# A change to a kernel

A Trainium2 kernel in raw Bass. Each change is traced through the code before it is run; then its result is given, and at the end why.

## The inputs

From the reference program:

~~~python
D_MODEL = 1024
BATCH = 1
SEQ = 1024
DEPTH = 1
DEC_BATCH = 8
DEC_SEQ = 16
PAST_LEN = 1024
CHUNK = 64
A_PAST_CHUNKS = 8
A_BAND = A_PAST_CHUNKS + 1
A_REACH = A_PAST_CHUNKS * CHUNK
N_HEADS_A = 8
HEAD_DIM_A = 64
WIDTH_A = N_HEADS_A * HEAD_DIM_A
REL_CLIP = 128
N_HEADS_B = 4
HEAD_DIM_B = 128
WIDTH_B = N_HEADS_B * HEAD_DIM_B
CONV_W = 4
B_CONV_DIM = 3 * WIDTH_B
N_HEADS_X = 4
HEAD_DIM_X = D_MODEL // N_HEADS_X
N_MEM = 256
D_FF = 2816
EPS = 1e-6
OFF_A = 0
OFF_B = OFF_A + 3 * WIDTH_A
OFF_Z = OFF_B + B_CONV_DIM
OFF_BETA = OFF_Z + WIDTH_B
OFF_DECAY = OFF_BETA + N_HEADS_B
OFF_GATE = OFF_DECAY + N_HEADS_B
N_IN = OFF_GATE + 2 * D_MODEL
kernel_name = 'hybrid_stream_band_attn_gated_delta_step'
~~~

The reference program's inputs, by name, type and shape:

~~~text
x_prompt: float32 [1, 1024, 1024]
x_sample: float32 [8, 16, 1024]
cache_a_k: float32 [1, 8, 512, 8, 64]
cache_a_v: float32 [1, 8, 512, 8, 64]
state_b_conv: float32 [1, 8, 3, 1536]
state_b_s: float32 [1, 8, 4, 128, 128]
cache_mem_k: float32 [1, 8, 256, 4, 256]
cache_mem_v: float32 [1, 8, 256, 4, 256]
mem_prompt: float32 [1, 256, 1024]
ffn1_norm: float32 [1, 1024]
ffn1_w_gate: float32 [1, 1024, 2816]
ffn1_w_up: float32 [1, 1024, 2816]
ffn1_w_down: float32 [1, 2816, 1024]
mix_norm: float32 [1, 1024]
w_in: float32 [1, 1024, 5640]
a_rel_bias: float32 [1, 8, 257]
b_conv_w: float32 [1, 4, 1536]
b_a_log: float32 [1, 4]
b_dt_bias: float32 [1, 4]
b_out_norm: float32 [1, 128]
w_branch_a: float32 [1, 512, 1024]
w_branch_b: float32 [1, 512, 1024]
w_mix_out: float32 [1, 1024, 1024]
xattn_norm: float32 [1, 1024]
mem_norm: float32 [1, 1024]
xattn_wq: float32 [1, 1024, 1024]
xattn_wk: float32 [1, 1024, 1024]
xattn_wv: float32 [1, 1024, 1024]
xattn_wo: float32 [1, 1024, 1024]
ffn2_norm: float32 [1, 1024]
ffn2_w_gate: float32 [1, 1024, 2816]
ffn2_w_up: float32 [1, 1024, 2816]
ffn2_w_down: float32 [1, 2816, 1024]
final_norm: float32 [1024]
~~~

## The kernel

This version passes the check below. Parts that the changes do not touch are left out, as marked.

~~~python
from contextlib import ExitStack
import numpy as np
import concourse.bass as bass
from concourse import mybir
F32 = mybir.dt.float32
F32R = mybir.dt.float32r
ALU = mybir.AluOpType
ACT = mybir.ActivationFunctionType
AX_X = mybir.AxisListType.X
P = 128
D = 1024
KD = D // P
SEQ = 1024
DB, DS = 8, 16
T = SEQ + DB * DS
NT_TILES = T // P
THIRD = T // 3
FF = 2816
NFF = FF // P
HA, DHA, REACH, REL = 8, 64, 512, 128
HB, DHB, CW = 4, 128, 4
HX, DHX, NMEM = 4, 256, 256
WIN = REACH + P
NBIAS = WIN + P
PADP, PADS = SEQ + CW - 1, DS + CW - 1
PADDED = PADP + DB * PADS
# ... lines 27 to 33 left out
        self.sem = ctx.enter_context(nc.semaphore(name))
        self.base = 0
    def at(self, k):
        return self.base + k
# ... lines 38 to 43 left out
    at = same.index(j)
    return (0, same[at - 1]) if at else (1, same[-1])
def load_units(sp, k, first, turns, turn, at_turn=None, then=None):
    def one(i, j):
        back, last = last_use(j, turn)
        if not (isinstance(i, int) and i < back):
            sp.wait_ge(k.unit_split.sem, k.unit_split.at(turn * i + (last + 1 - turn * back)))
        sp.dma_start(k.w_raw[slot(j, turn)][:, :], k.units[turn * i + (first + j)])\
            .then_inc(k.raw_landed[slot(j, turn)].sem, 16)
# ... lines 53 to 64 left out
def split_units(pool, k, turns, jobs, norm=None):
    turn = len(jobs)
    def one(i, j):
        s, same = slot(j, turn), sharing(j, turn)
        back, last = last_use(j, turn)
        if not (isinstance(i, int) and i < back):
            pool.wait_ge(k.dense_done.sem, k.dense_done.at(jobs[-1] * i + (jobs[last] - jobs[-1] * back)))
# ... lines 72 to 74 left out
        pool.wait_ge(k.unit_hi.sem, k.unit_hi.at(turn * i + (j + 1)))
# ... lines 76 to 85 left out
def product(pe, out, tiles, n0, n1):
    last = len(tiles) - 1
# ... lines 88 to 98 left out
class Filler:
    PIECES = 3 * KD
    def __init__(self, main, units, plan, ahead=0):
        self.main, self.units, self.plan, self.ahead = main, units, plan, ahead
# ... lines 103 to 106 left out
    def products(self, k, pe, i, place, xh, xl):
        turn, per_turn = self.main + self.units, 3 * (self.main + self.units)
        first = sum(self.plan[:place])
        for m in range(first, first + self.plan[place]):
            g, r = 3 * self.main + m // self.PIECES, m % self.PIECES
            u, n, part, c = g // 3, g % 3, r // KD, r % KD
            if r == 0:
                if n == 0:
                    pe.wait_ge(k.unit_split.sem, k.unit_split.at(turn * i + (turn * self.ahead + u + 1)))
                pe.wait_ge(k.evacuated.sem, k.evacuated.at(per_turn * i + (per_turn * self.ahead + g + 1)))
# ... lines 117 to 126 left out
def ffn_phase(nc, k, name, norm, x, xh, xl, work, bias_rows=None):
# ... lines 128 to 133 left out
    with nc.Block() as block:
        @block.sync
        def _(sp):
            load_units(sp, k, k.next_unit, turns, 6)
# ... lines 138 to 141 left out
        def _(pe):
            if norm:
                norm.tensor(pe)
            with pe.Fori(0, turns) as i:
# ... lines 146 to 179 left out
        def _(act):
# ... lines 181 to 186 left out
            with act.Fori(0, turns) as i:
                for c in range(2):
                    for n in range(3):
# ... lines 190 to 192 left out
                        act.activation(gate[:, n, :], k.ps[g % NPS][:, 0:THIRD], ACT.Silu)\
# ... lines 194 to 197 left out
        def _(dve):
# ... lines 199 to 202 left out
            with dve.Fori(0, turns) as i:
                for c in range(2):
                    for n in range(3):
# ... lines 206 to 211 left out
                        dve.tensor_tensor(hid[:, j % 2, :], up, gate[:, n, :], ALU.mult).then_inc(k.hid_made.sem, 1)
                        dve.tensor_tensor(h_hi[:, c, cols], up, gate[:, n, :], ALU.mult)\
# ... lines 214 to 219 left out
                for n in range(3):
                    for d in range(KD):
                        dve.wait_ge(k.dense_done.sem, k.dense_done.at(JOBS * i + (g + 1)))
                        xs = x[:, d, n * THIRD:(n + 1) * THIRD]
                        dve.scalar_tensor_tensor(out=xs, in0=k.ps[g % NPS][:, 0:THIRD], scalar=0.5, in1=xs,
                                                 op0=ALU.mult, op1=ALU.add).then_inc(k.x_added.sem, 1)
# ... lines 226 to 240 left out
class Norm:
# ... lines 242 to 275 left out
    def scale(self, dve, n):
# ... lines 277 to 283 left out
        for c in range(KD):
            mm = dve.scalar_tensor_tensor(out=self.tmp[:, b, c, :], in0=self.x[:, c, self.cols(n)],
                                          scalar=self.gains[:, c:c + 1], in1=self.rinv[:, b, :], op0=ALU.mult, op1=ALU.mult)
# ... lines 287 to 332 left out
def last_norm_phase(nc, k, norm):
    with nc.Block() as block:
# ... lines 335 to 344 left out
        def _(sp):
            for n in range(norm.nb):
                sp.wait_ge(norm.s.nscaled.sem, norm.s.nscaled.at(2 * n + 2))
                sp.dma_start(norm.out[:, :, norm.cols(n)], norm.tmp[:, n % 2]).then_inc(norm.s.nout[n % 2].sem, 16)
            for b in range(2):
                sp.wait_ge(norm.s.nout[b].sem, norm.s.nout[b].at(16 * len(range(b, norm.nb, 2))))
    norm.done()
class Core:
    def __init__(self, nc, ctx):
        self.nc, self.ctx, self.tokens, self.next_unit = nc, ctx, [], 0
        at = (nc.sbuf_base + 63) // 64 * 64
# ... lines 356 to 418 left out
        self.vw_ready = self.counter("vw_ready")
        self.o_done = self.counter("o_done")
        self.s_loaded = self.counter("s_loaded")
        self.wz_ready = self.counter("wz_ready")
        self.v8_ready = self.counter("v8_ready")
        self.pad_ready = self.counter("pad_ready")
        self.silued = self.counter("silued")
        self.convolved = self.counter("convolved")
# ... lines 427 to 429 left out
        self.s_final = self.counter("s_final")
        self.o_scaled = self.counter("o_scaled")
        self.o_normed = self.counter("o_normed")
        self.pad_landed = [self.counter(f"pad_landed{c}") for c in range(3)]
        self.z_landed, self.stash_clear = self.counter("z_landed"), self.counter("stash_clear")
        self.gate_sigmoid = self.counter("gate_sigmoid")
        self.third_landed = [self.counter(f"third_landed{b}") for b in range(2)]
# ... lines 437 to 442 stand in the diff
        self.s_decayed = self.counter("s_decayed")
        self.pre_split, self.pre_third = self.counter("pre_split"), self.counter("pre_third")
        self.pre_copied = self.counter("pre_copied")
# ... lines 446 to 449 left out
        self.kv_done, self.s_out, self.yb_stored = (self.counter("kv_done", 1), self.counter("s_out", 48),
                                                    self.counter("yb_stored", 16))
    def counter(self, name, tokens=0):
        s = Counter(self.nc, self.ctx, name)
        if tokens:
            self.tokens.append((s, tokens))
        return s
# ... lines 457 to 473 left out
def attention_phase(nc, k, make_norm, decay, xh, xl, x, x_to, work):
    at = [work]
# ... lines 476 to 480 left out
    vns = sb("a_vns", [DS, DB, P])
    at[0] = work + 4 * KD * T
    q, kt, vt = sb("a_q", [P, T]), sb("a_k", [P, T]), sb("a_v", [P, T])
    qbd = sb("a_qbd", [P, DB, 32])
    bias, bias_s = sb("a_bias", [P, 2, WIN]), sb("a_bias_s", [P, REACH + DS])
# ... lines 486 to 491 left out
    PAIRS, STEPS, ND = HA // 2, 18, 2
# ... lines 493 to 502 left out
    with nc.Block() as block:
        @block.sync
        def _(sp):
            decay.load(sp)
            def store_x():
                for c in range(KD):
                    sp.dma_start(x_to[c], x[:, c, :]).then_inc(k.loaded.sem, 16)
            load_units(sp, k, k.next_unit, PAIRS, 7, then=store_x)
# ... lines 511 to 514 left out
        def _(pe):
            def scores(i, s):
# ... lines 517 to 528 left out
                for b in range(4):
# ... lines 530 to 532 left out
                    mm = pe.matmul(psS[32 * b:32 * b + 32, REACH:REACH + DS], qbd[:, st, :],
                                   kt[:, SEQ + DS * st:SEQ + DS * (st + 1)], start=True, stop=True,
                                   tile_position=(0, 32 * b))
                mm.then_inc(k.scored.sem, 1)
            def turn_probs(i, s):
# ... lines 538 to 544 left out
                if s >= 16:
                    mm = pe.transpose(psT[0:DS, 4 * P:5 * P], sc[:, b, REACH:REACH + DS], k.ident[:, :])
                mm.then_inc(k.turned.sem, 1)
            def values(i, s):
# ... lines 549 to 562 left out
                for c in range(4):
# ... lines 564 to 567 left out
                    mm = pe.matmul(out, vns[0:DS, st, :], pt[0:DS, b, 4, 32 * c:32 * c + 32], start=False, stop=True)
# ... lines 569 to 573 left out
            with pe.Fori(0, PAIRS) as i:
# ... lines 575 to 587 left out
                for b in range(DB):
                    mm = pe.transpose(psS[0:DS, b * P:(b + 1) * P], vt[:, SEQ + DS * b:SEQ + DS * (b + 1)], k.ident[:, :])
# ... lines 590 to 606 left out
        def _(act):
            def evacuate(i, g):
                act.wait_ge(k.dense_done.sem, k.dense_done.at(DONE * i + (g + 1)))
                u, n = g // 3 - 3, g % 3
                row, src = stash[:, u % 2, :], k.ps[g % ND]
                if n == 0:
                    act.wait_ge(k.kv_slot[u % 2].sem, k.kv_slot[u % 2].at(32 * i + (16 * (u // 2) + 32)))
                if u == 3:
                    act.activation(row[:, n * THIRD:(n + 1) * THIRD], src[:, 0:THIRD], ACT.Copy)\
                        .then_inc(k.evacuated.sem, 1)
                elif n < 2:
                    act.activation(row[:, CW - 1 + n * THIRD:CW - 1 + (n + 1) * THIRD], src[:, 0:THIRD], ACT.Copy)\
                        .then_inc(k.evacuated.sem, 1)
                else:
                    act.activation(row[:, CW - 1 + 2 * THIRD:PADP], src[:, 0:THIRD - P], ACT.Copy)
                    act.activation(row[:, PADP:].rearrange("p (b c) -> p b c", c=PADS)[:, :, CW - 1:],
                                   src[:, THIRD - P:THIRD].rearrange("p (b c) -> p b c", c=DS), ACT.Copy)\
# ... lines 624 to 630 left out
            with act.Fori(0, PAIRS) as i:
                act.wait_ge(k.valued.sem, k.valued.at(STEPS * i + 1))
                loads = []
                for h in range(2):
                    loads.append((bias[:, h, :], shifted[2 * i + h][:, 0:WIN]))
                    for b in range(4):
                        r = 32 * b + 16 * h
                        loads.append((bias_s[r:r + 16, :], shifted[2 * i + h][0:16, 0:REACH + DS]))
                for dst, src in loads:
                    act.dma_start(dst, src).then_inc(k.a_loaded.sem, 16)
                for g in range(9):
# ... lines 642 to 644 left out
                    dst = (q, kt, vt)[g // 3][:, (g % 3) * THIRD:(g % 3 + 1) * THIRD]
                    act.activation(dst, k.ps[g % ND][:, 0:THIRD], ACT.Copy,
                                   scale=DHA ** -0.5 if g < 3 else 1.0).then_inc(k.evacuated.sem, 1)
                    if g == 5:
                        act.wait_ge(norm.s.nscaled.sem, norm.s.nscaled.at(2 * norm.nb))
                        act.wait_ge(k.loaded.sem, k.loaded.at(16 * KD))
                        for dst, src in ((kc[:], k.k_cache[i]), (vc[:], k.v_cache[i])):
                            act.dma_start(dst, src).then_inc(k.a_loaded.sem, 16)
# ... lines 653 to 658 left out
                act.activation(vns[:].rearrange("p t c -> p (t c)"), psS[0:DS, :], ACT.Copy).then_inc(k.vn_ready.sem, 1)
                def exps(s):
                    act.wait_ge(k.maxed.sem, k.maxed.at(STEPS * i + (s + 1)))
                    n = window(s // 2)[1] * P if s < 16 else REACH + DS
# ... lines 663 to 665 left out
                def copy_turned(s):
# ... lines 667 to 671 left out
                    if s >= 16:
                        act.activation(pt[0:DS, b, 4, :], psT[0:DS, 4 * P:5 * P], ACT.Copy)
                    act.activation(pt[:, b, 0:n, :].rearrange("p t c -> p (t c)"), psT[:, 0:n * P], ACT.Copy)\
                        .then_inc(k.pt_ready.sem, 1)
                def copy_o(s):
# ... lines 677 to 685 left out
                    for h in range(2):
                        hp = slice(64 * h, 64 * h + 64)
                        c0 = SEQ + 64 * (s - 16)
# ... lines 689 to 712 left out
        def _(dve):
# ... lines 714 to 721 left out
            with dve.Fori(0, PAIRS) as i:
                dve.wait_ge(k.evacuated.sem, k.evacuated.at(DONE * i + (3 + ND)))
                for h in range(2):
                    hp = slice(64 * h, 64 * h + 64)
                    dve.tensor_copy(qbd[hp, :, 16 * h:16 * h + 16], q[hp, SEQ:T].rearrange("p (b c) -> p b c", c=DS))\
# ... lines 727 to 733 left out
                def logits(s):
# ... lines 735 to 738 left out
                    if s < 16:
                        n = window(s // 2)[1] * P
                        add = bias[:, s % 2, WIN - n:WIN]
                    else:
                        n, add = REACH + DS, bias_s[:, :]
                    dve.tensor_tensor(sc[:, b, 0:n], psS[:, 0:n], add, ALU.add).then_inc(k.biased.sem, 1)
# ... lines 745 to 747 left out
                def normalise(s):
                    b = s % 2
                    n = window(s // 2)[1] * P if s < 16 else REACH + DS
# ... lines 751 to 753 left out
                    dve.tensor_scalar(sc[:, b, 0:n], sc[:, b, 0:n], rinv[:, b:b + 1], None, ALU.mult)\
# ... lines 755 to 775 left out
def delta_constants():
    j, i = np.arange(P)[:, None], np.arange(P)[None, :]
    same = j // DS == i // DS
    out = [j <= i, (j <= i) & same, np.where(j <= i, 0, NEG), np.where((j <= i) & same, 0, NEG), same]
    for level in range(7):
        half = 1 << level
# ... lines 782 to 788 stand in the diff
        at = [SBUF_END - 4 * (NM * P + DB) - 3 * 4 * KD * 8 - 32 * 3 - 736 - 3 * 160]
        def sb(name, shape, dt=F32):
            t = nc.alloc_sbuf_tensor_at(name, shape, dt, offset=at[0])
# ... lines 792 to 802 left out
        self.rate, self.dtb, self.gn = sb("b_rate", [P, HB]), sb("b_dtb", [P, HB]), sb("b_gn", [P, 1])
        self.per = sb("b_per", [P, HB, 5, NT_TILES])
        self.t1, self.t2, self.t3 = (sb(n, [P, HB, NT_TILES]) for n in ("b_t1", "b_t2", "b_t3"))
        self.banks, self.raw, self.sums = (k.ps[7], k.ps[2], k.ps[3]), k.ps[7][:, 400:], k.ps[3]
    def load(self, sp):
        k = self.k
        for dst, src in ((self.consts[:], k.b_consts), (self.w8[:], k.w_beta_decay),
                         (self.rate[:], k.a_log.partition_broadcast(P)), (self.dtb[:], k.dt_bias.partition_broadcast(P)),
                         (self.gn[:], k.b_gain)):
            sp.dma_start(dst, src).then_inc(k.b_loaded.sem, 16)
# ... lines 813 to 824 left out
    def block_sums(self, pe):
        k = self.k
        pe.wait_ge(k.pre.sem, k.pre.at(8))
        for dst, m16, m in ((0, self.upto16, self.upto), (64, self.same16, k.ones[:, :])):
            pe.matmul(self.sums[:, dst:dst + 32], m, self.t1[:, :, 0:8], start=True, stop=True)
            mm = pe.matmul(self.sums[:, dst + 32:dst + 36], m16, self.t1[:, :, 8:9], start=True, stop=True)
# ... lines 831 to 848 left out
    def both(self, off):
        return self.raw[:, 0:8 * NT_TILES].rearrange("p (t c) -> p c t", c=8)[:, off:off + HB, :]
# ... lines 851 to 862 left out
    def vector_before(self, dve):
        k, t1, t2, t3 = self.k, self.t1, self.t2, self.t3
        wide = [P, HB, NT_TILES]
        dve.wait_ge(k.pre_pe.sem, k.pre_pe.at(1))
        dve.tensor_scalar(t2[:], self.both(0), -1.0, None, ALU.mult).then_inc(k.pre.sem, 1)
        dve.tensor_tensor(t1[:], self.both(HB), self.dtb[:, :].unsqueeze(2).to_broadcast(wide), ALU.add)\
            .then_inc(k.pre.sem, 1)
        dve.wait_ge(k.pre.sem, k.pre.at(2))
        dve.tensor_scalar(t3[:], t1[:], -1.0, None, ALU.mult).then_inc(k.pre.sem, 1)
# ... lines 872 to 874 left out
        dve.tensor_scalar(t2[:], t2[:], 1.0, None, ALU.add).then_inc(k.pre.sem, 1)
# ... lines 876 to 878 left out
        dve.scalar_tensor_tensor(out=t1[:], in0=t1[:], scalar=0.0, in1=t3[:], op0=ALU.max, op1=ALU.add)\
            .then_inc(k.pre.sem, 1)
        dve.wait_ge(k.pre.sem, k.pre.at(7))
        dve.scalar_tensor_tensor(out=t1[:], in0=t1[:], scalar=-1.0, in1=self.rate[:, :].unsqueeze(2).to_broadcast(wide),
                                 op0=ALU.mult, op1=ALU.mult).then_inc(k.pre.sem, 1)
    def vector_behind(self, dve):
        k, t1, t2, t3, per = self.k, self.t1, self.t2, self.t3, self.per
        dve.wait_ge(k.pre_pe.sem, k.pre_pe.at(2))
        gc8, gc1 = self.sums[:, 0:32].rearrange("p (h t) -> p h t", h=HB), self.sums[:, 32:36].unsqueeze(2)
        gl8, gl1 = self.sums[:, 64:96].rearrange("p (h t) -> p h t", h=HB), self.sums[:, 96:100].unsqueeze(2)
        dve.tensor_copy(t2[:, :, 0:8], gc8).then_inc(k.pre.sem, 1)
        dve.tensor_copy(t2[:, :, 8:9], gc1).then_inc(k.pre.sem, 1)
        dve.tensor_scalar(per[:, :, 3, 0:8], gc8, -1.0, None, ALU.mult)
        dve.tensor_scalar(per[:, :, 3, 8:9], gc1, -1.0, None, ALU.mult).then_inc(k.pre.sem, 1)
        dve.wait_ge(k.pre.sem, k.pre.at(11))
        dve.tensor_tensor(t3[:, :, 0:8], gl8, per[:, :, 3, 0:8], ALU.add)
        dve.tensor_tensor(t3[:, :, 8:9], gl1, per[:, :, 3, 8:9], ALU.add).then_inc(k.pre.sem, 1)
        dve.wait_ge(k.pre_act.sem, k.pre_act.at(6))
        dve.tensor_tensor(per[:, :, 1, :], per[:, :, 0, :], t2[:], ALU.mult)
# ... lines 898 to 907 left out
def delta_phase(nc, k, decay, xh, xl, work):
    at = [work]
# ... lines 910 to 918 left out
    pad = sb("b_pad", [P, 3, PADDED])
    X, Y, P1 = (alias(n, [P, T], pad_at + 4 * T * m) for m, n in enumerate(("b_X", "b_Y", "b_P1")))
    yq_at = at[0]
    y = sb("b_y", [P, 3, T])
    yq, yk, yv = y[:, 0, :], y[:, 1, :], y[:, 2, :]
# ... lines 924 to 929 stand in the diff
    NT = sb("b_NT", [P, T])
    u = alias("b_u", [P, T], at[0] - 4 * T)
    intra = sb("b_intra", [P, T])
    S = sb("b_S", [P, 2, P])
    Sb, v8 = sb("b_Sb", [P, DB, P]), sb("b_v8", [P, DB, P])
    wz = sb("b_wz", [P, DB * (P + DS)])[:]
# ... lines 936 to 938 left out
    cst, cout = sb("b_cst", [P, 3, DB, CW - 1]), sb("b_cout", [P, 3, (DB + 1) * (CW - 1)])
    cw = sb("b_cw", [P, 3, CW])
    stash = sb("b_stash", [P, 2, THIRD])
    sh = sb("b_sh", [P, 5, NT_TILES])
    assert at[0] <= decay.offset
    ND = 2
    LV = 18
    PLAN = [PLAN_START] + [PLAN_NORM] * 6 + [PLAN_GROUP] * 3 + [PLAN_BEFORE] + [PLAN_LEVEL] * LV + [PLAN_STEP] * 8
# ... lines 947 to 955 left out
    with nc.Block() as block:
        @block.sync
        def _(sp):
# ... lines 959 to 964 stand in the diff
        @block.gpsimd
        def _(pool):
            split_units(pool, k, HB, (3, 6, 9, 12))
# ... lines 968 to 979 left out
        def _(pe):
            with pe.Fori(0, HB) as i:
# ... lines 982 to 991 left out
                for g in range(3):
# ... lines 993 to 1012 left out
                    for t in tiles:
                        mm = pe.transpose(k.ps[7][:, tile(t % 3)], yv[:, tile(t)], k.ident[:, :])
# ... lines 1015 to 1038 left out
                for g in range(3):
# ... lines 1040 to 1042 left out
                    for t in range(3 * g, 3 * g + 3):
                        pe.matmul(k.ps[2][:, tile(t % 3)], kbe[:, tile(t)], Y[:, tile(t)], start=True, stop=True)
                    for t in range(3 * g, 3 * g + 3):
                        mm = pe.matmul(k.ps[3][:, tile(t % 3)], Y[:, tile(t)], vb[:, tile(t)], start=True, stop=True)
# ... lines 1047 to 1049 left out
                for t in range(8):
# ... lines 1051 to 1056 left out
                    pe.wait_ge(k.qg_ready.sem, k.qg_ready.at(3 * i + (t // 3 + 1)))
                    pe.matmul(bank(6, t)[:, 0:P], s, yq[:, tile(t)], start=True, stop=False)
                    pe.wait_ge(k.vw_ready.sem, k.vw_ready.at(9 * i + (t + 1)))
                    pe.matmul(bank(4, t)[:, 0:P], kd[:, tile(t)], vw[:, t % 2, :], start=True, stop=True)\
# ... lines 1061 to 1067 stand in the diff
                    mm = pe.matmul(k.ps[2][:, 0:P], wz[:, tile(b)], Sb[:, b, :], start=(b == 0), stop=(b == DB - 1))
                mm.then_inc(k.ws_done.sem, 1)
                pe.wait_ge(k.o_copied.sem, k.o_copied.at(9 * i + 7))
                pe.wait_ge(k.vw_ready.sem, k.vw_ready.at(9 * i + 9))
                pe.matmul(k.ps[6][:, 0:P], vw[:, 0, :], intra[:, tile(8)], start=True, stop=False,
                          skip_group_check=True)
                for b in range(DB):
                    c = slice(b * DS, (b + 1) * DS)
                    mm = pe.matmul(k.ps[6][:, c], Sb[:, b, :], yq[:, SEQ + b * DS:SEQ + (b + 1) * DS],
                                   start=False, stop=(b == DB - 1), skip_group_check=True)
                mm.then_inc(k.o_done.sem, 1)
                pe.wait_ge(k.v8_ready.sem, k.v8_ready.at(i + 1))
# ... lines 1080 to 1082 left out
                mm.then_inc(k.kv_done.sem, 1)
# ... lines 1084 to 1091 left out
        def _(act):
            def evacuate(i, place):
                for g in filler.finished(place):
# ... lines 1095 to 1097 left out
                    act.activation(stash[:, b, :], k.ps[g % ND][:, 0:THIRD], ACT.Copy).then_inc(k.evacuated.sem, 1)
                    act.wait_ge(k.evacuated.sem, k.evacuated.at(12 * i + (g + 1 + ND)))
                    act.dma_start(k.gate_dram[4 * i + g // 3][:, third(g % 3)], stash[:, b, :])\
# ... lines 1101 to 1109 stand in the diff
                act.dma_start(z[:, :], k.proj_dram[4 * i + 3][:, 0:T]).then_inc(k.z_landed.sem, 16)
# ... lines 1111 to 1117 stand in the diff
                act.wait_ge(k.silued.sem, k.silued.at(4 * i + 4))
                def square(r, src):
                    if r >= 2:
                        act.wait_ge(k.sq_summed.sem, k.sq_summed.at(9 * i + (r - 1)))
                    act.activation(sq[:, r % 2, :], src, ACT.Square).then_inc(k.squared.sem, 1)
                def root(r, scale):
# ... lines 1124 to 1126 left out
                    elif r == 8:
                        act.wait_ge(k.o_normed.sem, k.o_normed.at(3 * i + 1))
# ... lines 1129 to 1162 left out
                for t in range(9):
                    act.wait_ge(k.o_done.sem, k.o_done.at(9 * i + (t + 1)))
# ... lines 1165 to 1172 left out
                        square(6 + g, oT[:, third(g)])
                    if g >= 1:
                        root(6 + g - 1, 1.0 / DHB)
# ... lines 1176 to 1219 stand in the diff
                    dve.scalar_tensor_tensor(out=a, in0=a, scalar=DHB ** -0.5 if r < 3 else 1.0, in1=rr[:, r % 2, :],
                                             op0=ALU.mult, op1=ALU.mult).then_inc(k.l2_done.sem, 1)
                for g in range(3):
                    dve.wait_ge(k.eg_ready.sem, k.eg_ready.at(3 * i + (g + 1)))
                    for t in range(3 * g, 3 * g + 3):
                        m = dve.scalar_tensor_tensor(out=DT[:, tile(t)], in0=k.ps[2][:, tile(t % 3)],
                                                     scalar=sh[:, 3, t:t + 1], in1=future if t < 8 else future16,
                                                     op0=ALU.add, op1=ALU.add)
# ... lines 1228 to 1230 left out
                    dve.tensor_tensor(intra[:, third(g)], k.ps[5][:, 0:THIRD], DT[:, third(g)], ALU.mult)
                    dve.tensor_tensor(NT[:, third(g)], k.ps[4][:, 0:THIRD], DT[:, third(g)], ALU.mult)\
                        .then_inc(k.nt_made.sem, 1)
                    dve.tensor_tensor(yq[:, third(g)], yq[:, third(g)], eg[:, third(g)], ALU.mult)\
                        .then_inc(k.qg_ready.sem, 1)
                    dve.wait_ge(k.nt_made.sem, k.nt_made.at(3 * i + (g + 1)))
                    dve.tensor_tensor(NT[:, third(g)], k.ps[3][:, 0:THIRD], NT[:, third(g)], ALU.mult)\
                        .then_inc(k.decayed.sem, 1)
                    dve.wait_ge(k.kv_turned.sem, k.kv_turned.at(3 * i + (g + 1)))
                    for dst, src, n in ((kbe, 6, 1), (kd, 6, 2), (vb, 7, 0)):
                        m = dve.tensor_tensor(by_tile(dst[:, third(g)]), by_tile(k.ps[src][:, 0:THIRD]),
                                              sh[:, n, 3 * g:3 * g + 3].unsqueeze(2).to_broadcast([P, 3, P]), ALU.mult)
# ... lines 1243 to 1246 left out
                for g in range(3):
                    dve.tensor_tensor(by_tile(MT[:, third(g)]), by_tile(NT[:, third(g)]), repeated(level_mask[0]),
                                      ALU.mult).then_inc(k.first_mask.sem, 1)
                    dve.wait_ge(k.first_mask.sem, k.first_mask.at(3 * i + (g + 1)))
                    dve.scalar_tensor_tensor(out=by_tile(Y[:, third(g)]), in0=by_tile(MT[:, third(g)]), scalar=-1.0,
                                             in1=repeated(k.ident[:, :]), op0=ALU.mult, op1=ALU.add)\
                        .then_inc(k.y_started.sem, 1)
                def mask_level(r):
# ... lines 1255 to 1257 left out
                    dve.tensor_tensor(by_tile(MT[:, third(g)]), by_tile(NT[:, third(g)]),
                                      repeated(level_mask[1 + r // 3]), ALU.mult).then_inc(k.masked_level.sem, 1)
# ... lines 1260 to 1276 left out
                dve.tensor_copy(wz.rearrange("p (b m) -> p b m", b=DB)[:, :, 0:DS],
                                wT[:, SEQ:T].rearrange("p (b c) -> p b c", c=DS)).then_inc(k.wz_ready.sem, 1)
                dve.memset(S[:, 0, :], 0.0).then_inc(k.s_ready.sem, 1)
                dve.wait_ge(k.s_ready.sem, k.s_ready.at(9 * i + 1))
                for t in range(8):
                    dve.wait_ge(k.ws_done.sem, k.ws_done.at(9 * i + (t + 1)))
                    if t >= 2:
# ... lines 1284 to 1289 stand in the diff
                    last = tile(t).stop - 1
                    dve.scalar_tensor_tensor(out=S[:, (t + 1) % 2, :], in0=S[:, t % 2, :], scalar=eg[:, last:last + 1],
                                             in1=bank(4, t)[:, 0:P], op0=ALU.mult, op1=ALU.add)\
                        .then_inc(k.s_ready.sem, 1)
                    dve.wait_ge(k.s_ready.sem, k.s_ready.at(9 * i + (t + 2)))
                dve.wait_ge(k.ws_done.sem, k.ws_done.at(9 * i + 9))
                dve.wait_ge(k.o_done.sem, k.o_done.at(9 * i + 7))
                dve.tensor_tensor(vw[:, 0, :], u[:, tile(8)], k.ps[2][:, 0:P], ALU.subtract).then_inc(k.vw_ready.sem, 1)
# ... lines 1298 to 1303 stand in the diff
                dve.wait_ge(k.kv_done.sem, k.kv_done.at(9 * i + 10))
                dve.wait_ge(k.s_decayed.sem, k.s_decayed.at(i + 1))
# ... lines 1306 to 1311 stand in the diff
                                             in1=rr[:, (6 + g) % 2, :], op0=ALU.mult, op1=ALU.mult)\
                        .then_inc(k.o_normed.sem, 1)
# ... lines 1314 to 1319 stand in the diff
    for c in range(3):
        k.pad_landed[c].base += 16 * HB
    k.z_landed.base += 16 * HB
    for sig, n in ((k.evacuated, 12), (k.dense_done, 12), (k.squared, 9), (k.lned, 9), (k.sq_summed, 9), (k.rooted, 9),
                   (k.per_ready, 1), (k.decayed, 3), (k.scaled, 3), (k.rows_spread, 3), (k.l2_done, 6), (k.grams, 3),
# ... lines 1325 to 1333 stand in the diff
    kv = nc.alloc_sbuf_tensor_at("m_kv", [P, 2, NMEM], F32, offset=work)
    nat = nc.alloc_sbuf_tensor_at("m_nat", [P, 2, NMEM], F32, offset=work + 8 * NMEM)
    pe_norm = {3: [lambda pe: norm.sums(pe, 0)], 5: [lambda pe: norm.sums(pe, 1)], 7: [lambda pe: norm.sums(pe, 2)]}
# ... lines 1337 to 1341 left out
    with nc.Block() as block:
        @block.sync
        def _(sp):
            load_units(sp, k, k.next_unit, 1, UNITS)
# ... lines 1346 to 1355 left out
        def _(pe):
# ... lines 1357 to 1359 left out
            def turn(j):
                pe.wait_ge(k.evacuated.sem, k.evacuated.at(j + 1 + 2))
                for h in range(2):
                    mm = pe.transpose(k.ps[2 + j % 2][:, h * P:(h + 1) * P], kv[:, j % 2, h * P:(h + 1) * P],
                                      k.ident[:, :])
                mm.then_inc(k.turned.sem, 1)
            for j in range(UNITS):
# ... lines 1367 to 1372 left out
                if j >= 1:
                    turn(j - 1)
                for step in pe_norm.get(j, []):
                    step(pe)
            turn(UNITS - 1)
# ... lines 1378 to 1426 left out
def load_third(eng, k, st, sources, n):
    if n >= 2:
        eng.wait_ge(k.third_split.sem, k.third_split.at(n - 1))
    for c, src in sources:
        eng.dma_start(st[n % 2][:, c:c + 4, :], src[:, :, n * THIRD:(n + 1) * THIRD])\
# ... lines 1432 to 1444 left out
def merge_phase(nc, k, sources, yh, yl, hi, lo, work, stage):
# ... lines 1446 to 1455 left out
    with nc.Block() as block:
        @block.sync
        def _(sp):
            for n in range(2):
                load_third(sp, k, st, sources, n)
            load_units(sp, k, k.next_unit, 1, KD)
# ... lines 1462 to 1504 left out
        def _(dve):
            third_lower(dve, k, st, yh, yl, 0)
            third_lower(dve, k, st, yh, yl, 1)
            for j in range(JOBS):
# ... lines 1509 to 1512 left out
                dve.tensor_tensor(a1[:, j % 2, :], k.ps[2 * (j % 2)][:, 0:THIRD], gt[:, j % 2, 0, :], ALU.mult)
                dve.tensor_tensor(b1[:, j % 2, :], k.ps[2 * (j % 2) + 1][:, 0:THIRD], gt[:, j % 2, 1, :], ALU.mult)\
# ... lines 1515 to 1518 left out
                dve.tensor_tensor(m1[:, j % 2, :], a1[:, j % 2, :], b1[:, j % 2, :], ALU.add).then_inc(k.merged.sem, 1)
# ... lines 1520 to 1529 left out
def residual_phase(nc, k, x, xh, xl, sources=None, work=None, x_from=None):
# ... lines 1531 to 1533 left out
    with nc.Block() as block:
        @block.sync
        def _(sp):
            if sources:
                for n in range(2):
                    load_third(sp, k, st, sources, n)
            load_units(sp, k, k.next_unit, 1, KD)
# ... lines 1541 to 1566 left out
        def _(dve):
# ... lines 1568 to 1570 left out
            for j, (m, n) in enumerate(order):
# ... lines 1572 to 1577 left out
                dve.tensor_tensor(xs, xs, k.ps[j % NPS][:, 0:THIRD], ALU.add).then_inc(k.x_added.sem, 1)
# ... lines 1579 to 1586 left out
def cross_phase(nc, k, make_norm, xh, xl, room1, room2):
    at = {1: room1, 2: room2}
# ... lines 1589 to 1601 left out
    filler = Filler(0, 2, [32] + [8] * 8 + [0, 8] + [4] * 8 + [8], ahead=1)
# ... lines 1603 to 1605 left out
    with nc.Block() as block:
        @block.sync
        def _(sp):
            load_units(sp, k, k.next_unit, HX, 2)
# ... lines 1610 to 1613 left out
        def _(pe):
# ... lines 1615 to 1636 left out
            def values(i, s, fill):
# ... lines 1638 to 1641 left out
                for c in range(2):
# ... lines 1643 to 1647 left out
                    for b in range(DB):
                        for j in range(2):
                            mm = pe.matmul(o[:, c * P + DS * b:c * P + DS * (b + 1)],
# ... lines 1651 to 1670 left out
            def turn(i, fill):
                if fill:
                    filler.products(k, pe, i, 0, xh, xl)
                pe.wait_ge(k.q_moved.sem, k.q_moved.at(2 * i + 2))
                pe.wait_ge(k.a_loaded.sem, k.a_loaded.at(32 * i + 32))
                for s in range(STEPS + 2):
                    if s == 8:
                        pe.wait_ge(k.streams_loaded.sem, k.streams_loaded.at(80 * i + 80))
                        pe.wait_ge(k.qbd_ready.sem, k.qbd_ready.at(i + 1))
                    if s < STEPS:
                        scores(i, s)
                    if s >= 2:
                        values(i, s - 2, fill)
                    if fill and s <= STEPS:
                        filler.products(k, pe, i, s + 1, xh, xl)
                    if 1 <= s <= STEPS:
                        turn_probs(i, s - 1)
                if fill:
                    filler.products(k, pe, i, 19, xh, xl)
# ... lines 1690 to 1693 left out
        def _(act):
            def evacuate(i, g, ahead):
                act.wait_ge(k.dense_done.sem, k.dense_done.at(6 * i + (6 * ahead + g + 1)))
# ... lines 1697 to 1703 left out
            def turn(i, fill):
                act.wait_ge(k.valued.sem, k.valued.at(STEPS * i + 1))
                for dst, src in ((mk[:], k.mem_out[bass.ds(2 * i, 2)].rearrange("c p m -> p c m")),
                                 (mv[:].rearrange("p c j d -> p c (j d)"),
                                  k.mem_turned[bass.ds(2 * i + 8, 2)].rearrange("c p m -> p c m"))):
                    act.dma_start(dst, src).then_inc(k.a_loaded.sem, 16)
                act.wait_ge(k.evacuated.sem, k.evacuated.at(6 * i + 8))
                act.activation(q[:, 0, :], qn[:, 0, :], ACT.Copy).then_inc(k.q_moved.sem, 1)
                for dst, src in ((sk[:, 0], k.mem_k[i][:, 0]), (sk[:, 1], k.mem_k[i][:, 1]),
                                 (sv[0][:, 0:4], k.mem_v[i][:, 0:4]), (sv[1][:, 0:2], k.mem_v[i][:, 4:6]),
                                 (sv[1][:, 2:4], k.mem_v[i][:, 6:8])):
                    act.dma_start(dst, src).then_inc(k.streams_loaded.sem, 16)
# ... lines 1716 to 1805 left out
def hybrid_layer(nc, io):
    with ExitStack() as ctx:
# ... lines 1808 to 1812 left out
        k.b_gain, k.conv_state, k.conv_w, k.state_s = io["b_gain"], io["conv_state"], io["conv_w"], io["state_s"]
        k.mem_k, k.mem_v = io["mem_k"], io["mem_v"]
        k.y_out, k.a_k_out, k.a_v_out, k.conv_out = io["y_out"], io["a_k_out"], io["a_v_out"], io["conv_out"]
# ... lines 1816 to 1836 left out
        with nc.Block() as block:
            @block.sync
            def _(sp):
                for dst, src in ((mem[:], by_frame(k.memt)), (k.gains[:], k.gains_dram), (k.ident[:], k.ident_dram)):
                    sp.dma_start(dst, src).then_inc(k.loaded.sem, 16)
                sp.dma_start(x_early[:], by_frame(k.xt)).then_inc(k.x_loaded.sem, 16)
                sp.wait_ge(k.loaded.sem, k.loaded.at(48))
                for s, n in k.tokens:
                    sp.sem_inc(s.sem, n)
# ... lines 1846 to 1894 left out
def kernel(**inputs):
# ... lines 1896 to 1936 left out
    yp, ys = frames(r["y_out"])
# ... lines 1938 to 1947 left out
~~~

## The check

Each version is built for the chip and then run in the instruction-level simulator with its race detector on. The run must end, and the outputs must be finite and agree with the reference within bounds. A version can fail by a data race, a semaphore race, a deadlock, NaN or inf, wrong values, a read of memory that it has not written, or a refusal by the build. The simulator fills memory that was never written with NaN and refuses most reads of bytes that still belong to an earlier tile.

## Change 1, to the kernel above

~~~diff
--- before.py
+++ after.py
@@ -437,6 +437,7 @@
         self.third_hi, self.third_split = self.counter("third_hi"), self.counter("third_split")
         self.x_landed = [self.counter(f"x_landed{c}") for c in range(KD)]
         self.q_moved, self.streams_loaded = self.counter("q_moved"), self.counter("streams_loaded")
+        self.conv_loaded, self.conv_stored = self.counter("conv_loaded"), self.counter("conv_stored")
         self.tap = self.counter("tap")
         self.nt_made = self.counter("nt_made")
         self.first_mask = self.counter("first_mask")
@@ -782,7 +783,8 @@
         out.append((i // (2 * half) == j // (2 * half)) & (i % (2 * half) >= half) & (j % (2 * half) < half))
     streams = (j // DS) == np.arange(DB)[None, :]
     return np.concatenate([np.asarray(m, np.float32) for m in out + [streams]], axis=1)
-PLAN_START, PLAN_NORM, PLAN_GROUP, PLAN_BEFORE, PLAN_LEVEL, PLAN_STEP = 96, 6, 8, 8, 4, 6
+PLAN_START, PLAN_NORM, PLAN_GROUP, PLAN_BEFORE, PLAN_LEVEL, PLAN_STEP = 48, 6, 8, 8, 5, 8
+FIRST_TAP = 2
 class Decay:
     def __init__(self, nc, k):
         NM = 12
@@ -924,6 +926,7 @@
     oT, MT = alias("b_oT", [P, T], yq_at + 4 * T), alias("b_MT", [P, T], yq_at + 8 * T)
     z = sb("b_z", [P, T])
     kbe, kd, vb = sb("b_kbe", [P, T]), sb("b_kd", [P, T]), sb("b_vb", [P, T])
+    before_silu = (kbe[:, :], vb[:, :], yv)
     eg = sb("b_eg", [P, T])
     DT = sb("b_DT", [P, T])
     wT = alias("b_wT", [P, T], at[0] - 4 * T)
@@ -959,6 +962,8 @@
             def projections(i):
                 if not isinstance(i, int):
                     sp.wait_ge(k.wu_done.sem, k.wu_done.at(3 * i))
+                for dst, src in ((cst[:], k.conv_state[i]), (cw[:], k.conv_w[i])):
+                    sp.dma_start(dst, src).then_inc(k.conv_loaded.sem, 16)
                 for c in range(3):
                     sp.dma_start(pad[:, c, :], k.proj_dram[4 * i + c]).then_inc(k.pad_landed[c].sem, 16)
             load_units(sp, k, k.next_unit, HB, 4, projections)
@@ -1061,7 +1066,7 @@
                         .then_inc(k.kv_done.sem, 1)
                     pe.matmul(bank(6, t)[:, 0:P], vw[:, t % 2, :], intra[:, tile(t)], start=False, stop=True)\
                         .then_inc(k.o_done.sem, 1)
-                pe.wait_ge(k.s_loaded.sem, k.s_loaded.at(80 * i + 80))
+                pe.wait_ge(k.s_loaded.sem, k.s_loaded.at(48 * i + 48))
                 pe.wait_ge(k.wz_ready.sem, k.wz_ready.at(i + 1))
                 pe.wait_ge(k.s_ready.sem, k.s_ready.at(9 * i + 9))
                 for b in range(DB):
@@ -1101,9 +1106,7 @@
                         .then_inc(k.kv_slot[b].sem, 16)
             with act.Fori(0, HB) as i:
                 act.wait_ge(k.kv_done.sem, k.kv_done.at(9 * i + 1))
-                act.wait_ge(k.s_out.sem, k.s_out.at(48 * i + 48))
-                act.dma_start(cst[:], k.conv_state[i]).then_inc(k.s_loaded.sem, 16)
-                act.dma_start(cw[:], k.conv_w[i]).then_inc(k.s_loaded.sem, 16)
+                act.wait_ge(k.s_out.sem, k.s_out.at(32 * i + 48))
                 for b in range(3):
                     bb = slice(3 * b, min(DB, 3 * b + 3))
                     act.dma_start(Sb[:, bb, :], k.state_s[i][:, bb, :]).then_inc(k.s_loaded.sem, 16)
@@ -1111,7 +1114,10 @@
                 evacuate(i, 0)
                 for c in range(3):
                     act.wait_ge(k.convolved.sem, k.convolved.at(3 * i + (c + 1)))
-                    act.activation(y[:, c, :], y[:, c, :], ACT.Silu).then_inc(k.silued.sem, 1)
+                    if c == 1:
+                        act.wait_ge(k.yb_stored.sem, k.yb_stored.at(16 * i + 16))
+                    act.activation(y[:, c, :], before_silu[c], ACT.Silu).then_inc(k.silued.sem, 1)
+                act.dma_start(k.conv_out[i], cout[:]).then_inc(k.conv_stored.sem, 16)
                 act.wait_ge(k.z_landed.sem, k.z_landed.at(16 * i + 16))
                 act.activation(z[:, :], z[:, :], ACT.Silu).then_inc(k.silued.sem, 1)
                 act.preload_act_table_set("natural_log_exp_and_others")
@@ -1176,44 +1182,60 @@
                 act.wait_ge(k.s_final.sem, k.s_final.at(i + 1))
                 act.dma_start(k.p_s_out[i], S[:, 0, :]).then_inc(k.s_out.sem, 16)
                 act.dma_start(k.s_s_out[i], Sb[:]).then_inc(k.s_out.sem, 16)
-                act.dma_start(k.conv_out[i], cout[:]).then_inc(k.s_out.sem, 16)
                 act.wait_ge(k.o_scaled.sem, k.o_scaled.at(3 * i + 3))
                 act.dma_start(k.yb_dram[i], oT[:, :]).then_inc(k.yb_stored.sem, 16)
             act.wait_ge(k.yb_stored.sem, k.yb_stored.at(16 * HB + 16))
-            act.wait_ge(k.s_out.sem, k.s_out.at(48 * HB + 48))
+            act.wait_ge(k.s_out.sem, k.s_out.at(32 * HB + 48))
+            act.wait_ge(k.conv_stored.sem, k.conv_stored.at(16 * HB))
             for b in range(2):
                 act.wait_ge(k.kv_slot[b].sem, k.kv_slot[b].at(96 * HB + 32))
         @block.vector
         def _(dve):
             dve.memset(wz, 0.0)
-            with dve.Fori(0, HB) as i:
+            def convolution(i, ahead):
+                def prepare():
+                    dve.wait_ge(k.conv_loaded.sem, k.conv_loaded.at(32 * i + (32 * ahead + 32)))
+                    for c in range(3):
+                        dve.wait_ge(k.pad_landed[c].sem, k.pad_landed[c].at(16 * i + (16 * ahead + 16)))
+                        dve.memset(pad[:, c, 0:CW - 1], 0.0)
+                        m = dve.tensor_copy(pad[:, c, PADP:].rearrange("p (b c) -> p b c", c=PADS)[:, :, 0:CW - 1],
+                                            cst[:, c])
+                    m.then_inc(k.pad_ready.sem, 1)
+                    dve.wait_ge(k.pad_ready.sem, k.pad_ready.at(i + (ahead + 1)))
+                    if ahead:
+                        dve.wait_ge(k.conv_stored.sem, k.conv_stored.at(16 * i + 16))
+                def tap(c, j):
+                    pp, ss = pad[:, c, 0:PADP], pad[:, c, PADP:].rearrange("p (b c) -> p b c", c=PADS)
+                    out = before_silu[c]
+                    yp, ys = out[:, 0:SEQ], out[:, SEQ:T].rearrange("p (b c) -> p b c", c=DS)
+                    w = cw[:, c, j:j + 1]
+                    if j == 0:
+                        dve.tensor_scalar(yp, pp[:, 0:SEQ], w, None, ALU.mult)
+                        m = dve.tensor_scalar(ys, ss[:, :, 0:DS], w, None, ALU.mult)
+                        m.then_inc(k.tap.sem, 1)
+                        return
+                    dve.wait_ge(k.tap.sem, k.tap.at(9 * i + (9 * ahead + 3 * c + j)))
+                    dve.scalar_tensor_tensor(out=yp, in0=pp[:, j:j + SEQ], scalar=w, in1=yp, op0=ALU.mult, op1=ALU.add)
+                    m = dve.scalar_tensor_tensor(out=ys, in0=ss[:, :, j:j + DS], scalar=w, in1=ys,
+                                                 op0=ALU.mult, op1=ALU.add)
+                    if j < CW - 1:
+                        m.then_inc(k.tap.sem, 1)
+                        return
+                    dve.tensor_copy(cout[:, c, 0:CW - 1], pp[:, SEQ:PADP])
+                    m = dve.tensor_copy(cout[:, c, CW - 1:].rearrange("p (b c) -> p b c", c=CW - 1), ss[:, :, DS:PADS])
+                    m.then_inc(k.convolved.sem, 1)
+                return prepare, [(c, j) for c in range(3) for j in range(CW)], tap
+            prepare, taps, tap = convolution(0, 0)
+            prepare()
+            for c, j in taps:
+                tap(c, j)
+            def turn(i, final):
+                prepare, taps, tap = convolution(i, 1)
+                def next_taps(n):
+                    if not final:
+                        for _ in range(n):
+                            tap(*taps.pop(0))
                 dve.tensor_copy(sh[:], per[:, i]).then_inc(k.per_ready.sem, 1)
-                dve.wait_ge(k.s_loaded.sem, k.s_loaded.at(80 * i + 80))
-                dve.wait_ge(k.yb_stored.sem, k.yb_stored.at(16 * i + 16))
-                for c in range(3):
-                    dve.wait_ge(k.pad_landed[c].sem, k.pad_landed[c].at(16 * i + 16))
-                    dve.memset(pad[:, c, 0:CW - 1], 0.0)
-                    m = dve.tensor_copy(pad[:, c, PADP:].rearrange("p (b c) -> p b c", c=PADS)[:, :, 0:CW - 1],
-                                        cst[:, c])
-                m.then_inc(k.pad_ready.sem, 1)
-                dve.wait_ge(k.pad_ready.sem, k.pad_ready.at(i + 1))
-                for c in range(3):
-                    pp, ss = pad[:, c, 0:PADP], pad[:, c, PADP:].rearrange("p (b c) -> p b c", c=PADS)
-                    yp, ys = y[:, c, 0:SEQ], y[:, c, SEQ:T].rearrange("p (b c) -> p b c", c=DS)
-                    for j in range(CW):
-                        w = cw[:, c, j:j + 1]
-                        if j == 0:
-                            dve.tensor_scalar(yp, pp[:, 0:SEQ], w, None, ALU.mult)
-                            m = dve.tensor_scalar(ys, ss[:, :, 0:DS], w, None, ALU.mult)
-                        else:
-                            dve.wait_ge(k.tap.sem, k.tap.at(9 * i + (3 * c + j)))
-                            dve.scalar_tensor_tensor(out=yp, in0=pp[:, j:j + SEQ], scalar=w, in1=yp,
-                                                     op0=ALU.mult, op1=ALU.add)
-                            m = dve.scalar_tensor_tensor(out=ys, in0=ss[:, :, j:j + DS], scalar=w, in1=ys,
-                                                         op0=ALU.mult, op1=ALU.add)
-                        m.then_inc(k.tap.sem if j < CW - 1 else k.convolved.sem, 1)
-                    dve.tensor_copy(cout[:, c, 0:CW - 1], pp[:, SEQ:PADP])
-                    dve.tensor_copy(cout[:, c, CW - 1:].rearrange("p (b c) -> p b c", c=CW - 1), ss[:, :, DS:PADS])
                 for r in range(6):
                     dve.wait_ge(k.rooted.sem, k.rooted.at(9 * i + (r + 1)))
                     a = y[:, r // 3, third(r % 3)]
@@ -1284,6 +1306,10 @@
                         dve.wait_ge(k.o_done.sem, k.o_done.at(9 * i + (t - 1)))
                     dve.tensor_tensor(vw[:, t % 2, :], u[:, tile(t)], bank(2, t)[:, 0:P], ALU.subtract)\
                         .then_inc(k.vw_ready.sem, 1)
+                    if t == FIRST_TAP and not final:
+                        prepare()
+                    if t >= FIRST_TAP:
+                        next_taps(1)
                     dve.wait_ge(k.kv_done.sem, k.kv_done.at(9 * i + (t + 1 + 1)))
                     if t >= 1:
                         dve.wait_ge(k.o_done.sem, k.o_done.at(9 * i + t))
@@ -1298,6 +1324,7 @@
                 dve.wait_ge(k.vw_ready.sem, k.vw_ready.at(9 * i + 9))
                 dve.tensor_tensor(v8[:], vw[:, 0:1, :].to_broadcast([P, DB, P]),
                                   streams.unsqueeze(2).to_broadcast([P, DB, P]), ALU.mult).then_inc(k.v8_ready.sem, 1)
+                next_taps(3)
                 dve.wait_ge(k.o_done.sem, k.o_done.at(9 * i + 9))
                 dve.tensor_tensor(Sb[:], Sb[:], eg[:, SEQ:T].rearrange("p (b c) -> p b c", c=DS)[:, :, DS - 1:DS]
                                   .to_broadcast([P, DB, P]), ALU.mult).then_inc(k.s_decayed.sem, 1)
@@ -1306,6 +1333,7 @@
                 dve.tensor_tensor(Sb[:, 0:4, :], Sb[:, 0:4, :], k.ps[4].rearrange("p (b c) -> p b c", c=P), ALU.add)
                 dve.tensor_tensor(Sb[:, 4:8, :], Sb[:, 4:8, :], k.ps[5].rearrange("p (b c) -> p b c", c=P), ALU.add)\
                     .then_inc(k.s_final.sem, 1)
+                next_taps(1)
                 for g in range(3):
                     dve.wait_ge(k.rooted.sem, k.rooted.at(9 * i + (6 + g + 1)))
                     dve.scalar_tensor_tensor(out=oT[:, third(g)], in0=oT[:, third(g)], scalar=gn[:, 0:1],
@@ -1314,6 +1342,11 @@
                     dve.wait_ge(k.o_normed.sem, k.o_normed.at(3 * i + (g + 1)))
                     dve.tensor_tensor(oT[:, third(g)], oT[:, third(g)], z[:, third(g)], ALU.mult)\
                         .then_inc(k.o_scaled.sem, 1)
+                    next_taps(2 if g == 2 else 0)
+                assert final or not taps
+            with dve.Fori(0, HB - 1) as i:
+                turn(i, False)
+            turn(HB - 1, True)
     units_done(k, HB, 4)
     for b in range(2):
         k.kv_slot[b].base += 96 * HB
@@ -1325,9 +1358,9 @@
                    (k.kv_turned, 3), (k.y_started, 3), (k.y_turned, 3), (k.x_started, 3), (k.masked_level, LV),
                    (k.p1_ready, LV), (k.p1_done, LV), (k.level_done, LV), (k.corrected, LV), (k.w_ready, 3),
                    (k.u_ready, 3), (k.wu_done, 3), (k.s_ready, 9), (k.ws_done, 9), (k.o_copied, 9), (k.qg_ready, 3),
-                   (k.vw_ready, 9), (k.kv_done, 9), (k.o_done, 9), (k.s_loaded, 80), (k.wz_ready, 1), (k.v8_ready, 1),
+                   (k.vw_ready, 9), (k.kv_done, 9), (k.o_done, 9), (k.s_loaded, 48), (k.wz_ready, 1), (k.v8_ready, 1),
                    (k.pad_ready, 1), (k.silued, 4), (k.convolved, 3), (k.eg_ready, 3), (k.dt_args, 3), (k.dt_ready, 3),
-                   (k.s_final, 1), (k.s_out, 48), (k.o_scaled, 3), (k.o_normed, 3), (k.yb_stored, 16), (k.tap, 9),
+                   (k.s_final, 1), (k.s_out, 32), (k.conv_loaded, 32), (k.conv_stored, 16), (k.o_scaled, 3), (k.o_normed, 3), (k.yb_stored, 16), (k.tap, 9),
                    (k.nt_made, 3), (k.first_mask, 3), (k.s_decayed, 1)):
         sig.base += n * HB
 def memory_phase(nc, k, own_norm, norm, xh, xl, work):
~~~

### Trace

1. The diff, in order.
 - Two counters are added: `conv_loaded`, `conv_stored`.
 - The `PLAN_*` values become 48, 6, 8, 8, 5, 8, and `FIRST_TAP = 2`.
 - `before_silu` names `kbe`, `vb`, `yv`.
 - SP's `projections` loads `cst` and `cw` (32 per head).
 - PE waits `s_loaded` at 48 per turn.
 - ACT drops those two loads and waits `s_out` at 32i+48.
 - ACT's Silu reads `before_silu[c]`, waits `yb_stored` at c == 1, and stores `cout` on `conv_stored`. The final waits change to match.
 - DVE gets `convolution(i, ahead)`, a prologue for head 0, and `turn`, with taps of head i+1 placed in the state loop and after it. Its `s_loaded` and `yb_stored` waits are gone.
 - Bases become `s_loaded` 48, `s_out` 32, `conv_loaded` 32, `conv_stored` 16.

2. Does the tap list come out even? There are 3·4 = 12 taps. Steps t = 2..7 take 6, then 3, 1, and 2 at g == 2, which makes 12. The assertion holds for the `Fori` body over i = 0..2. Turn 3 has `final` true and takes none. Heads convolved are 0 by the prologue and 1, 2, 3 by the body.

3. The `tap` counts. Each c increments at j = 0, 1, 2, so 9 per head. For head 0, c=1, j=1, the wait is 3+1 = 4, met by three from c=0 and one from c=1 j=0. In turn 1 (head 2), c=2 j=3 waits 9+9+9 = 27, equal to 18 earlier plus 9. `pad_ready` is waited at i+2 for head i+1. `convolved` gives 3 per head and ACT waits 3i+c+1. All agree.

4. Where do the taps land while turn i still runs? `tap` writes c=0 to `kbe` at t = 2..5, c=1 to `vb` at t = 6, 7 and after `v8`, and c=2 to `yv` from after `v8`. PE reads `kbe` and `vb` in the products before `wu_done`. DVE has passed `ws_done.at(9 * i + (t + 1))` by then, and the Trainium skill's TensorE page says matmuls complete in program order, so those reads are over. `MT` is the alias of `yv`, and its level products also come before the state loop. `yq` is still read by PE at t = 7 and for the streams, but no tap touches it. `oT` is the alias of `yk`, and no tap touches that either. `wT` and `u` alias `DT` and `NT`, not these buffers. The placement of `sq` and `rr` is left out.

5. Silu then moves data across buffers. Could ACT overwrite `yq` too early? ACT finishes turn i-1 with `o_scaled` at its full 3, which follows `o_done` 9, so the PE reads of `yq` are finished. For c == 1 the output `y[:, 1, :]` is `oT`, whose store from turn i-1 must be complete. The wait at 16i+16 counts the 16 starting tokens plus i stores. At i=0 it passes, and at i=3 it needs three stores. This replaces the removed DVE wait.

6. Can DVE rewrite `kbe` or `vb` in turn i before Silu has read it? DVE writes them from the transposes after waiting for `rooted` at 9i+1..9i+6. ACT produces those after all three `Silu` instructions on its FIFO queue. Ordered.

7. `pad` for head i+1 shares bytes with `X`, `Y`, `P1`: 3·1179·4 = 14148 bytes against 3·1152·4 = 13824. SP issues it after `wu_done.at(3 * i)` with its own i, hence after the last `Y` product of the previous turn. DVE waits `pad_landed` at 16i+32 and `conv_loaded` at 32i+64, both full counts. The DMA page says that only the full count means landed. Each wait covers every increment that can have been issued, as the next pair follows the next turn's `wu_done`.

8. `cst` and `cw` have a new writer. The head i+1 load starts after turn i's `wu_done`. DVE read head i's copies in turn i-1 or the prologue, and PE's turn i work rests on later DVE increments of turn i. No overlap. The first load needs no predecessor inside the phase, and the block boundary precedes it.

9. `cout` is written at c=0 j=3 of head i+1. The store of head i is issued by ACT after `convolved` 3i+3. `prepare` with `ahead` waits `conv_stored` at 16i+16 before any tap. At i=0 that is 16, one store. The last wait, 16·4 = 64, equals four stores. Both copies into `cout` now precede the `convolved` increment, which sits on the second copy, so the store reads finished bytes.

10. Waits removed from DVE. `s_loaded` on DVE protected its use of `Sb`. The remaining use is after `o_done` at 9i+9, which PE signals after its own `s_loaded` wait at 48i+48. Three loads give 48. The old wait also ordered `dve.memset(S[:, 0, :], 0.0)` after the previous `p_s_out` store. ACT waits `s_out` at 32i+48 at turn start, then makes `rooted`, and DVE has waited `rooted` before the memset. With 48 tokens and 32 per turn, the value at turn 2 is 112 against a wait of 112. Closed.

11. Can the new wait inside turn i deadlock? DVE at t=2 needs SP to reach `projections` of the next turn, plus `wu_done` (already given) and `conv_stored` (issued early by ACT). SP must first have loaded turn i's four units. Where `load_units` calls `at_turn` is in lines left out. Called at the start of a turn, SP needs only splits that products of turn i-1 release. By the end of the levels PE has done 48+36+24+8+90 = 206 pieces, past unit 1's end at 144. No cycle shows on the printed lines.

12. Filler counts. The old plan sums to 96+36+24+8+72+48 = 284 and the new to 48+36+24+8+90+64 = 270, against 4·72 = 288. The remainder of 4 or 18 belongs to left-out lines. A group is 24 pieces, and any place after the first completes at most one. Group g needs the evacuation of g-2, finished at least 24 pieces earlier, so ACT is several places past it. The first place now needs fewer evacuations than 96 pieces did.

13. Operands. The taps keep their forms, all tensors fp32 in SBUF from partition 0, so inputs share a start quadrant. `i` in the peeled turn is the integer 3, legal in `per[:, i]` and the counts. The two small counters add no SBUF.

14. Weighing: every new count balances and each removed wait has a replacement chain. The riskiest access is the tap write into `kbe` at t=2 of the same turn, closed by `dve.wait_ge(k.ws_done.sem, k.ws_done.at(9 * i + (t + 1)))`. What remains is the hidden call point of `at_turn` and the hidden plan remainder. The forecast is a pass.

Verdict before the run: it passes the check (chance of passing: 82 in 100).

### Result

The version passed the check.

## Why change 1 passed

A near version deadlocked:

~~~text
DeadlockException: Deadlock detected!
simulate(): machine quiescent with 23 timeline(s) still parked — deadlock:
  The program has branches, so an instruction said to be still to come may never run.
  Core 0: ACT is stuck at I-5337 (Activation, kernel.py:1119): convolved (Sem195) is 3 and must be >= 4. Everything found on this core that adds to it has run; 
~~~

From that version to this one:

~~~diff
--- before.py
+++ after.py
@@ -1230,8 +1230,8 @@
             for c, j in taps:
                 tap(c, j)
-            def turn(i, last):
+            def turn(i, final):
                 prepare, taps, tap = convolution(i, 1)
                 def next_taps(n):
-                    if not last:
+                    if not final:
                         for _ in range(n):
                             tap(*taps.pop(0))
@@ -1307,5 +1307,5 @@
                     dve.tensor_tensor(vw[:, t % 2, :], u[:, tile(t)], bank(2, t)[:, 0:P], ALU.subtract)\
                         .then_inc(k.vw_ready.sem, 1)
-                    if t == FIRST_TAP and not last:
+                    if t == FIRST_TAP and not final:
                         prepare()
                     if t >= FIRST_TAP:
@@ -1344,5 +1344,5 @@
                         .then_inc(k.o_scaled.sem, 1)
                     next_taps(2 if g == 2 else 0)
-                assert last or not taps
+                assert final or not taps
             with dve.Fori(0, HB - 1) as i:
                 turn(i, False)
~~~

The place most easily broken is the flag that keeps `turn` from emitting the next head's convolution in the peeled last turn. The body of `turn` already holds `last = tile(t).stop - 1` in the state loop. The near version named the parameter `last`, so that line rebinds it: 127 after t = 0 and 255 after t = 1. At t = 2, `if t == FIRST_TAP and not last` is false. `next_taps` is a closure over the same variable, so `if not last` skips every tap as well. `assert last or not taps` passes on the nonzero number with all 12 taps still in the list.

Only the prologue's convolution was emitted, which gives three increments. In the turn i = 1 ACT waits `k.convolved.at(3 * i + (c + 1))`, that is 4. The message says exactly this: `convolved` "is 3 and must be >= 4".

This version uses `final`, which nothing in `turn` assigns. It stays False in the `Fori` body, and all 12 taps are emitted: 6 + 3 + 1 + 2. The rule comes from the code: a Python parameter is an ordinary local, and an inner function reads its current value. The message pins the effect. A simulator pass does not settle how the chip behaves.

The trace in hindsight. Step 2 decided it, with 6 + 3 + 1 + 2 = 12 taps and `final` true only in turn 3. It took the flag as constant, which is right here, but never tested it against `last = tile(t).stop - 1`, the one line that sank the near version.

Step 12 is false in "so ACT is several places past it": with `PLAN_START` 48, group 0 ends in place 0 and group 2 begins in place 1, one place later. The sums 284, 270 and 288 are right.

Steps 11 and 12 rested on left-out lines: where `load_units` calls `at_turn`, and who issues the 18 remaining pieces. The pass does not show those lines, but it shows that neither causes a fault in the simulator.

To carry over. When a static flag is added as a parameter to a long builder function or used in its closure, search the body for assignments to the same name, and check that a closing assertion cannot be satisfied by the overwritten value.
